# A change to a kernel

A Trainium2 kernel in raw Bass. Each change is traced through the code before it is run; then its result is given, and at the end why.

## The inputs

From the reference program:

~~~python
D_MODEL = 1024
BATCH = 1
SEQ = 256
DEPTH = 2
PLE_DIM = 256
HEAD_DIM = 64
SB_WIDTH = D_MODEL // 4
SB_HEADS = SB_WIDTH // HEAD_DIM
MLA_WIDTH = D_MODEL // 2
MLA_HEADS = MLA_WIDTH // HEAD_DIM
MLA_NOPE_DIM = 64
MLA_ROPE_DIM = 32
MLA_V_DIM = HEAD_DIM
MLA_Q_RANK = 384
MLA_KV_RANK = 256
CONV_WIDTH = D_MODEL // 4
CONV_K = 3
MIX_WIDTH = SB_WIDTH + MLA_WIDTH + CONV_WIDTH
IN_SIZES = (SB_WIDTH, SB_WIDTH, SB_WIDTH,
            MLA_Q_RANK, MLA_KV_RANK, MLA_ROPE_DIM,
            CONV_WIDTH, CONV_WIDTH, CONV_WIDTH)
IN_WIDTH = sum(IN_SIZES)
D_FF = 2816
Q_BLOCK = 128
ROPE_BASE = 10000.0
EPS = 1e-6
NEG_INF = -1e30
GRID_W = 64
CTX_LEN = 256
N_MIXERS = 4
ROPE_THETA = 10000.0
NORM_EPS = 1e-6
NEG_INF_2 = -1e30
DA_HEADS = D_MODEL // (2 * HEAD_DIM)
DA_V_DIM = 2 * HEAD_DIM
SWA_HEADS = D_MODEL // HEAD_DIM
SWA_KV_HEADS = 4
SWA_WINDOW = 128
GA_HEADS = D_MODEL // HEAD_DIM
GA_KV_HEADS = 4
NA_HEADS = D_MODEL // HEAD_DIM
NA_ROWS = 8
NA_COLS = 16
N_GROUPS = 4
def setup_inputs(seed=0):
    out = dict(first_inputs(seed))
    for name, value in second_inputs(seed + 1).items():
        if name != "x":
            out[name + "_2"] = value
    return out
def setup_inputs(seed=0):
    import zlib
    import numpy as np
    out = dict(_drawn_inputs(seed))
    spreads = {}
    factors = {'g_mla_q': 6.288,
     'g_mla_kv': 4.125,
     'g_ffn2_post': 2.867,
     'g_ple_pre': 3.799,
     'mod_b_2': 4.044,
     'norm1_g_2': 8.0,
     'norm2_g_2': 8.0,
     'a_lam_2': 5.555,
     'a_subln_g_2': 8.0,
     'b_sink_2': 8.0,
     'moe_router_g_b_2': 8.0,
     'moe_router_e_b_2': 8.0,
     'final_g_2': 2.887}
    for name, (base, spread) in spreads.items():
        noise = np.random.default_rng([zlib.crc32(name.encode()), seed]).standard_normal(out[name].shape)
        drawn = base * np.exp(spread * noise) if base else spread * noise
        out[name] = jnp.asarray(drawn.astype(out[name].dtype))
    for name, factor in factors.items():
        out[name] = (out[name] * factor).astype(out[name].dtype)
    return out
~~~

## The kernel

This version passes the check below. Parts that the changes do not touch are left out, as marked.

~~~python
from contextlib import ExitStack
import numpy as np
import concourse.bass as bass
from concourse import mybir
F32 = mybir.dt.float32
I32 = mybir.dt.int32
ALU = mybir.AluOpType
ACT = mybir.ActivationFunctionType
AX = mybir.AxisListType.X
ENG = mybir.EngineType
P = 128
D = 1024
KT = D // P
S = 256
# ... lines 15 to 20 left out
NE = 32
BLOCK = (32, 32)
LAM_INIT = 0.8 - 0.6
MAXROWS = 32 * NE + 2 * 2 * S
# ... lines 25 to 31 left out
    def up(self, *what):
        self.count[1] += self.each
        self.table[(self.name,) + what] = self.count[1]
        return self.sem, self.each
    def at(self, *what):
        return self.sem, self.known[(self.name,) + what] if self.known else 1
# ... lines 38 to 40 left out
    def last(self):
        return self.sem, self.n
SIGNALS = {
    "pe_setup": "setup_turned cols_turned", "pe_norm": "post_summed norm_summed", "pe_gate_up": "ffn_gu", "pe_down": "ffn_down",
    "pe_mod": "mod_product mod_turned", "pe_mixer": "mx_product mx_pe", "pe_ple": "ple_product ple_p_turned", "pe_tokens": "t_summed",
    "pe_project": "pr_tile pr_rot", "pe_values": "v_tile", "pe_attend": "sc_done tw_turned av_done", "pe_out": "o_turned out_tile",
# ... lines 47 to 53 left out
    "dve_tokens": "t_gain t_recip t_normed", "dve_project": "pr_cos pr_sin pr_out", "dve_values": "v_out_dve",
    "dve_attend": "sc_dve wt_dve tw_dve av_out_dve", "dve_out": "o_recip o_scaled out_added", "dve_router": "r_logits_out r_dve",
    "dve_moe": "moe_combined moe_added", "dve_rows": "xr_step", "dve_picked": "xs_step", "dve_final": "final_step",
    "pool_setup": "zeros_set upad_zero", "pool_squares": "squares conv_u", "pool_moe": "pool_ended", "pool_pairs": "xs_paired",
}
# ... lines 59 to 65 stand in the diff
def common_constants():
    sel = np.zeros((P, 2))
    for g in range(4):
        sel[32 * g, 0] = sel[32 * g + 1, 1] = 1
    return {"ident": np.eye(P), "ones": np.ones((P, P)), "sel": sel}
# ... lines 71 to 113 left out
    at, where = 0, {}
# ... lines 115 to 120 left out
class Kernel:
# ... lines 122 to 128 left out
        self.arena = stack.enter_context(nc.sbuf_tensor("arena", [P, ARENA], F32))
        self.ps = stack.enter_context(nc.psum_tensor("ps", [P, 8, BANK], F32))
# ... lines 131 to 150 left out
    def first_memory(self):
# ... lines 152 to 154 left out
        self.eps, self.zero = self.take(1), self.take(2)
        self.cols2 = self.take(2, P)
        self.mod = self.take(DEPTH * 48, 2)
# ... lines 158 to 194 left out
        self.ybuf = self.nc.dram_tensor("expert_out", [MAXROWS + 2 * P, D], F32).ap()
# ... lines 196 to 198 left out
        self.g1 = [C[:, l * KT:(l + 1) * KT] for l in range(DEPTH)]
        self.g2 = [C[:, (2 + l) * KT:(3 + l) * KT] for l in range(DEPTH)]
        self.gf, self.subln = C[:, 32:40], C[:, 56:57]
        a = self.a
        tmp = [t[:, 0, 0:P] for t in (self.cvb, self.cvc, self.cvh)]
        self.rows = [(self.rowst, [a[n].rearrange("l (k p) -> (l k) p", p=P) for n in GAINS]),
                     (tmp[0], [a["g_mla_q"].rearrange("l (k p) -> (l k) p", p=P), a["g_mla_kv"].rearrange("l (k p) -> (l k) p", p=P),
                               a["w_conv"].rearrange("l j (k p) -> (l j k) p", p=P)]),
                     (tmp[1], [a["norm1_g_2"].rearrange("l (k p) -> (l k) p", p=P), a["norm2_g_2"].rearrange("l (k p) -> (l k) p", p=P),
                               a["final_g_2"].rearrange("(k p) -> k p", p=P), a["c_2"].rearrange("o (k p) -> (o k) p", p=P),
                               a["c_ctx_2"].rearrange("(k p) -> k p", p=P), a["a_subln_g_2"]]),
# ... lines 210 to 215 left out
        self.slots2 = [self.take(4096) for _ in range(6)]
        self.const2 = self.constants("constants_const2", second_constants(), 1850)
        self.h2 = self.take(KT, 2 * S)
        self.Q, self.K, self.V = (self.take(KT, 2 * S) for _ in range(3))
        self.pad = self.arena[:, self.top:self.top + 4096]
        self.sqb = self.take(4, BANK)
        self.take(KT * S - 4 * BANK)
        self.rscale2 = self.take(S)
        self.pr2 = self.take(2, 2 * BANK)
        self.at = self.take(2, 4 * P)
        self.lnA = self.take(2, 2 * KT)
        self.st = self.take(4, 16)
        self.ss, self.sink = self.take(32), self.take(16)
# ... lines 229 to 231 left out
        self.Kflat = self.K.rearrange("p a b -> p (a b)")
# ... lines 233 to 239 left out
        at = (i * DEPTH + l) * KT
        return self.cols[:, at:at + KT]
    def gain_mla(self, l):
        at = P
        return self.cols[:, at + l * 3:at + l * 3 + 3], self.cols[:, at + 6 + l * 2:at + 6 + l * 2 + 2]
    def conv_w(self, l, i, j):
        at = P + 10 + (l * 3 + i) * 2 + j
        return self.cols[:, at:at + 1]
    def mod_col(self, l, which, k, s):
        at = l * 48 + which * 8 + k
        return self.mod[:, at, s:s + 1]
def sp_setup(k):
    sp, s, a = k.nc.sync, k.s, k.a
# ... lines 253 to 255 left out
    sp, s, a = k.nc.sync, k.s, k.a
# ... lines 257 to 261 left out
    for i, (dst, parts) in enumerate(k.rows):
# ... lines 263 to 306 left out
    V, s = k.nc.vector, k.s
# ... lines 308 to 320 left out
    V, s = k.nc.vector, k.s
# ... lines 322 to 325 left out
    V, s = k.nc.vector, k.s
    prod = k.cq[:, 1, 0:2 * 64].rearrange("p (a b) -> p a b", a=2)
    lv = k.lt.rearrange("p (a t) b -> p a t b", t=2)
    step = s["lam_step"]
# ... lines 330 to 341 left out
    V, s, t, R = k.nc.vector, k.s, k.rope_t, ROPE
    step = s["rope_step"]
# ... lines 344 to 389 left out
        last = pe.matmul(k.ps[:, 0, 0:S], k.c["ones"], k.sq[:, t, :], start=(t == 0), stop=(t == 7))
    last.then_inc(*s["post_summed"].up(l, name))
def dve_post_norm(k, l, name, y, gain):
    V, s, r = k.nc.vector, k.s, k.rscale[:, 0:S]
# ... lines 394 to 457 left out
    V, s, r = k.nc.vector, k.s, k.rscale[:, S:2 * S]
# ... lines 459 to 464 left out
    slot = (c + f) % 2
# ... lines 466 to 474 left out
    sp, s = k.nc.sync, k.s
# ... lines 476 to 480 left out
    sp, s = k.nc.sync, k.s
    wg, wu, wd = (k.a[n].rearrange("l (k p) f -> p (l k) f", p=P) for n in FFN_W[f])
    def gate_up(c):
        slot, g, u, _ = ffn_views(k, f, c)
# ... lines 485 to 487 left out
        slot, _, _, d = ffn_views(k, f, c)
# ... lines 489 to 512 left out
        slot, g, u, _ = ffn_views(k, f, T // 2)
# ... lines 514 to 527 left out
        slot, _, _, d = ffn_views(k, f, T // 2)
# ... lines 529 to 539 left out
        slot, g, u, _ = ffn_views(k, f, 0)
# ... lines 541 to 583 left out
        last = pe.matmul(k.ps[32 * g:32 * g + 32, bank, :], k.cs[:, t, :], k.mslots[slot][:, t, :], start=(t % 2 == 0), stop=(t % 2 == 1),
                         tile_position=(0, 32 * g), skip_group_check=True)
# ... lines 586 to 590 left out
        last = pe.matmul(k.ps[:, bank, at + 2 * q:at + 2 * q + 2], row[:, q * P:(q + 1) * P], k.c["sel"], start=True, stop=True, skip_group_check=True)
    last.then_inc(*s["mod_turned"].up(l, m))
def dve_modulation_out(k, l, m, bank, at):
    V, s = k.nc.vector, k.s
# ... lines 595 to 624 left out
    V, s = k.nc.vector, k.s
# ... lines 626 to 654 left out
SCORE_BANKS = (5, 0, 6, 4, 7, 1)
# ... lines 656 to 662 left out
def score_group(k, g):
    bank = SCORE_BANKS[g]
# ... lines 665 to 667 left out
def sp_mixer(k, l):
    sp, s, a = k.nc.sync, k.s, k.a
# ... lines 670 to 672 left out
        at, n = IN_AT[name]
# ... lines 674 to 698 left out
    rows = k.ybuf.rearrange("(n p) d -> p n d", p=P)
# ... lines 700 to 712 left out
    pe, s, c, ps, h = k.nc.tensor, k.s, k.c, k.ps, k.h
    done, on = s["mx_product"], s["mx_pe"]
# ... lines 715 to 724 left out
        for bank, name in enumerate(("q", "k")):
# ... lines 726 to 734 left out
        last = product("cq", j, k.banks(4, 2, S)[:, j, :], k.hu)
# ... lines 736 to 742 left out
        last = pe.matmul(ps[ROPE, 7, 0:S], w[:, t, 256:288], h[:, t, :], start=(t == 0), stop=(t == KT - 1), tile_position=(0, 64), skip_group_check=True)
# ... lines 744 to 746 left out
        last = pe.matmul(ps[:, 5, 0:S], c["ones"], k.sq[:, t, :], start=(t == 0), stop=(t == 2), skip_group_check=True)
# ... lines 748 to 753 left out
        last = pe.matmul(ps[:, 2 + hd % 2, (hd // 2) * P:(hd // 2 + 1) * P], k.sbk[r, hd // 2, P:S], k.sbq[r, hd // 2, P:S],
                         start=True, stop=True, skip_group_check=True)
# ... lines 756 to 758 left out
        last = pe.matmul(ps[:, 6, 0:S], c["ones"], k.sq[:, 3 + t, :], start=(t == 0), stop=(t == 1), skip_group_check=True)
# ... lines 760 to 833 left out
        at = 2 * (hd % 2) + hd // 2
        pe.matmul(ps[o, 3, (hd // 2) * S:(hd // 2 + 1) * S], k.sbv[:, 0, hd * 64:(hd + 1) * 64], az[:, at, 0:S], start=(hd // 2 == 0), stop=False, skip_group_check=True)
        last = pe.matmul(ps[o, 3, (hd // 2) * S + P:(hd // 2 + 1) * S], k.sbv[:, 1, hd * 64:(hd + 1) * 64], az[:, at, S:S + P],
                         start=False, stop=True, skip_group_check=True)
# ... lines 838 to 853 left out
        last = pe.matmul(ps[o, b, col + P:col + S], k.v[:, 1, hd * 64:(hd + 1) * 64], k.pt[:, hd, S:S + P], start=False, stop=True, skip_group_check=True)
# ... lines 855 to 868 left out
    act, s, ps = k.nc.scalar, k.s, k.ps
    up, on = s["mx_act"], s["mx_pe"]
# ... lines 871 to 890 left out
    act.activation(az, az, ACT.Exp, scale=-1.0).then_inc(*up.up())
    act.wait_ge(*up.last())
    act.activation(az, az, ACT.Ln, bias=1.0).then_inc(*up.up(l, "log"))
# ... lines 894 to 925 left out
def dve_mixer(k, l):
    V, s, c, ps = k.nc.vector, k.s, k.c, k.ps
    up, on = s["mx_dve"], s["mx_pe"]
# ... lines 929 to 982 left out
    scale = float((64 + 32) ** -0.5)
# ... lines 984 to 1028 left out
def sp_ple(k, l):
    sp, s, a = k.nc.sync, k.s, k.a
    wg = a["w_ple_gate"].rearrange("l (k p) f -> p (l k) f", p=P)
    wp = a["w_ple_proj"].rearrange("l (k p) f -> p (l k) f", p=P)
    rows = a["p"].rearrange("l a (t q) d -> q (l a t) d", q=P)
# ... lines 1034 to 1050 left out
    pe, s, ps = k.nc.tensor, k.s, k.ps
# ... lines 1052 to 1103 left out
    V, s = k.nc.vector, k.s
# ... lines 1105 to 1119 left out
def sp_chunk(k, n, slot, src, *before):
    sp, s = k.nc.sync, k.s
    for w in before:
        sp.wait_ge(*w)
    width = src.shape[1] * src.shape[2]
    dst = k.slots2[slot][:, 0:width].rearrange("p (a b) -> p a b", a=src.shape[1])
    sp.dma_start(dst, src).then_inc(*s[f"slot{slot}"].up("chunk", n))
def chunk_view(k, slot, width):
    return k.slots2[slot][:, 0:KT * width].rearrange("p (k f) -> p k f", k=KT)
def columns(w, at, n=512):
    return w.rearrange("(k p) f -> p k f", p=P)[:, :, at:at + n]
def pe_sums(k, tag, t, w):
    pe, s = k.nc.tensor, k.s
    pe.wait_ge(*s["t_squared"].at(tag, t))
    pe.matmul(k.ps[:, 7, 0:w], k.c["ones"], k.sqb[:, t % 4, 0:w], start=(t == 0), stop=(t == KT - 1), skip_group_check=True).then_inc(*s["t_summed"].up(tag, t))
def act_square(k, tag, t, w):
    act, s = k.nc.scalar, k.s
    if t >= 4:
        act.wait_ge(*s["t_summed"].at(tag, t - 4))
    act.activation(k.sqb[:, t % 4, 0:w], k.x[:, t, 0:w], ACT.Square).then_inc(*s["t_squared"].up(tag, t))
def act_modulated(k, tag, which, l, streams):
    act, s = k.nc.scalar, k.s
    r = k.at[:, 0, :]
    act.wait_ge(*s["t_summed"].at(tag, KT - 1))
    for st in streams:
        act.activation(r[:, st * S:(st + 1) * S], k.ps[:, 7, st * S:(st + 1) * S], ACT.Sqrt, scale=1.0 / D, bias=k.eps[:, 0:1]).then_inc(*s["t_root"].up(tag, st))
    for t in range(KT):
        for st in streams:
            H = k.h2[:, t, st * S:(st + 1) * S]
            act.wait_ge(*s["t_normed"].at(tag, t, st))
            act.activation(H, H, ACT.Identity, bias=k.mod_col(l, which, t, st)).then_inc(*s["t_made"].up(tag, t, st))
def dve_modulated(k, tag, which, l, streams):
    V, s = k.nc.vector, k.s
    gains = (k.g1 if which == 0 else k.g2)[l]
    r = k.at[:, 0, :]
    for st in streams:
        at = l * 48 + which * 8 + 8
        V.scalar_tensor_tensor(k.lnA[:, st, 0:KT], k.mod[:, at:at + 8, st], 1.0, gains, ALU.add, ALU.mult).then_inc(*s["t_gain"].up())
    V.wait_ge(*s["t_gain"].last())
    for st in streams:
        V.wait_ge(*s["t_root"].at(tag, st))
        V.reciprocal(r[:, st * S:(st + 1) * S], r[:, st * S:(st + 1) * S]).then_inc(*s["t_recip"].up())
    V.wait_ge(*s["t_recip"].last())
    for t in range(KT):
        for st in streams:
            c = slice(st * S, (st + 1) * S)
            V.scalar_tensor_tensor(k.h2[:, t, c], k.x[:, t, c], k.lnA[:, st, t:t + 1], r[:, c], ALU.mult, ALU.mult).then_inc(*s["t_normed"].up(tag, t, st))
def pe_project(k, tag, first, slots, ntok, tiles, dup=False, made=None, behind=None):
    pe, s = k.nc.tensor, k.s
    def rotate(j):
        pe.wait_ge(*s["pr_copied"].at(tag, j))
        if j >= 2:
            pe.wait_ge(*s["pr_sin"].at(tag, j - 2))
        elif behind:
            pe.wait_ge(*s["pr_sin"].at(behind, 6 + j))
        pe.matmul(k.ps[:, 4 + j % 2, 0:S], k.c["rotx"], k.pr2[:, j % 2, 0:S], start=True, stop=True, skip_group_check=True).then_inc(*s["pr_rot"].up(tag, j))
    n = tiles * 64 if dup else 512
    for j in range(tiles):
        slot = slots[j // 4]
        w = chunk_view(k, slot, n)
        if j % 4 == 0:
            pe.wait_ge(*s[f"slot{slot}"].at("chunk", first + j // 4))
        if j >= 4:
            pe.wait_ge(*s["pr_out"].at(tag, j - 4))
        elif behind:
            pe.wait_ge(*s["pr_out"].at(behind, 4 + j))
        halves = ((0, 64), (64, 64)) if dup else ((0, P),)
        for o, m in halves:
            c0 = j * 64 if dup else (j % 4) * P
            for t in range(KT):
                if made is not None and j == 0:
                    pe.wait_ge(*made[t])
                last = pe.matmul(k.ps[o:o + m, j % 4, 0:ntok], w[:, t, c0:c0 + m], k.h2[:, t, 0:ntok], start=(t == 0), stop=(t == KT - 1),
                                 tile_position=(0, o), skip_group_check=True)
        last.then_inc(*s["pr_tile"].up(tag, j))
        if j > 0:
# ... lines 1196 to 1222 stand in the diff
    for c in range(0, cols, 512):
        m = min(512, cols - c)
        slot = slots[c // 512]
        w = chunk_view(k, slot, m)
        pe.wait_ge(*s[f"slot{slot}"].at("chunk", first + c // 512))
# ... lines 1228 to 1234 left out
def act_values(k, tag, l, cols):
    act, s = k.nc.scalar, k.s
    for n in range(1, cols // min(512, cols) * 4, 2):
        m = min(512, cols)
        act.wait_ge(*s["v_tile"].at(tag, n))
        act.activation(k.vtok[l][:, n % 4, n // 4 * 512:n // 4 * 512 + m], k.ps[:, 6 + n % 2, 0:m], ACT.Copy).then_inc(*s["v_out_act"].up(tag, n))
# ... lines 1241 to 1358 left out
def dve_attend_b(k, items):
# ... lines 1360 to 1362 left out
    for n in range(N + 2):
        if n < N:
            st = k.st[:, n % 4, :]
            sink = k.sink[:, 2 * items[n][0]:2 * items[n][0] + 2]
# ... lines 1367 to 1446 left out
class Routing:
# ... lines 1448 to 1452 left out
    def choice_tiles(self):
        nt = self.nt
# ... lines 1455 to 1478 left out
    def step(self, name, g, i, per):
        return self.n[name].sem, g * per + i + 1
class Picked(Routing):
    def __init__(self, k, l):
# ... lines 1483 to 1499 left out
        self.yring = k.at.rearrange("p a b -> p (a b)")
# ... lines 1501 to 1507 stand in the diff
        self.numbers(l)
# ... lines 1509 to 1535 left out
def expert_slots(e):
    return ((2, 3, 4), (5, 0, 1), (6, 7, 9))[e % 3]
# ... lines 1538 to 1549 stand in the diff
    slot = (row_slots if l else expert_slots)(e)[i]
    w = k.a[f"moe_w_{name}_2"]
    if i < 2:
        src = w.rearrange("l e (p k) f -> p (l e) (k f)", p=P)[:, e + l * NE, :]
        dst = k.wslots[slot]
    else:
        q = P // BLOCK[l]
        src = w.rearrange("l e (q p j) d -> p (l e q) (j d)", q=q, p=P)[:, (e + l * NE) * q:(e + l * NE + 1) * q, :]
        dst = k.wslots[slot].rearrange("p (q d) -> p q d", q=q)
    sp.dma_start(dst, src).then_inc(*s[f"slot{slot}"].up("expert", l, e))
def sp_experts_rows(k, m, first):
    sp, s, l = k.nc.sync, k.s, m.l
    for p in range(3 * NE):
        sp.wait_ge(*(first[ROW_SLOTS[p]] if p < 10 else s["moe_ended"].at(l, "expert", (p - 10) // 3)))
        sp_expert_part(k, l, p // 3, p % 3)
def sp_experts(k, m, first):
    sp, s, l = k.nc.sync, k.s, m.l
    for e in range(NE):
        if e >= 3:
            sp.wait_ge(*s["moe_ended"].at(l, "expert", e - 3))
# ... lines 1570 to 1573 left out
def pe_count(k, m):
    pe, s, ps, c, l, nt = k.nc.tensor, k.s, k.ps, k.c, m.l, m.nt
# ... lines 1576 to 1584 left out
def dve_first_of(k, m, vals, n, mx, eq, oh):
    V, r, nt = k.nc.vector, k.s["r_dve"], m.nt
# ... lines 1587 to 1596 left out
def dve_choice(k, m):
    V, s, ps, c, l, nt, BL = k.nc.vector, k.s, k.ps, k.c, m.l, m.nt, m.BL
# ... lines 1599 to 1655 left out
def first_block(k, m, e, engine):
    nc, last = k.nc, MAXROWS // m.BL
    loaded = nc.values_load(m.ibase[0:1, e:e + 1], engines=(engine,), min_val=0, max_val=last, skip_runtime_bounds_check_because="sums of block counts")
    held = nc.alloc_registers(f"first_block{nc.next_id()}", engines=(engine,))
    nc.regs_alu(held, loaded, 0, op=ALU.max)
    return nc.snap(held, min_val=0, max_val=last)
# ... lines 1662 to 1752 left out
def act_project_picked(k, m):
# ... lines 1754 to 1775 left out
    act.activation(m.root.rearrange("p (t c) -> p t c", t=4)[:, :, 0], ps[:, 3, 144:148], ACT.Sqrt, scale=1.0 / D, bias=k.eps[:, 0:1]).then_inc(*s["xs_root"].up())
    act.activation(k.lnA[:, 0, KT:KT + 1], k.eps, ACT.Exp)
    act.wait_ge(*s["xs_turned"].at("root"))
    act.activation(m.rootT, ps[:, 1, 0:P], ACT.Copy).then_inc(*s["xs_row"].up())
def dve_project_picked(k, m):
    V, s = k.nc.vector, k.s
    for j in range(KT):
        V.wait_ge(*s["out_tile"].at(0, j))
        for st in range(2):
            X = k.x[:, j, st * S:(st + 1) * S]
# ... lines 1786 to 1789 left out
        if j == 1:
            V.wait_ge(*s["xs_prepared"].at("bias"))
            for st in range(2):
                last = V.tensor_tensor(m.bias2[:, st, :], k.ps[:, 3, 36 * st:36 * st + 36], m.bias, ALU.add)
            last.then_inc(*s["xs_step"].up("bias"))
def dve_picked_factors(k, m):
    V, s = k.nc.vector, k.s
# ... lines 1797 to 1803 stand in the diff
        V.tensor_tensor(m.shifts[:, st, :, :], k.c["ident"].unsqueeze(1).broadcast_to([P, KT, P]), shift.unsqueeze(2).broadcast_to([P, KT, P]), ALU.mult).then_inc(*r.up())
    V.wait_ge(*r.last())
    for st in range(2):
        V.tensor_reduce(m.wsum[:, 36 * st:36 * st + 36], m.wsh[:, st, :, :].rearrange("p k e -> p e k"), AX, ALU.add)
        V.tensor_tensor(m.wp[:, st, :, :], m.wr, m.gains[:, st, :].unsqueeze(2).broadcast_to([P, KT, 36]), ALU.mult)
    V.memset(m.root, 0.0)
    V.memset(m.zero, 0.0).then_inc(*r.up("factors"))
def act_router_picked(k, m):
# ... lines 1812 to 1814 left out
    for t, half in HALVES:
        act.wait_ge(*s["xs_shifted"].at(t, half))
        act.activation(permuted(m.rows[:, t, :], half), k.ps[:, HALF_BANKS[t, half], :].rearrange("p (j a b) -> p b j a", j=4, b=KT), ACT.Copy,
                       scale=m.r[:, t:t + 1]).then_inc(*s["xs_out"].up(t, half))
# ... lines 1819 to 1848 left out
def pe_experts_picked(k, m):
    pe, s, ps, l, BL, W, F = k.nc.tensor, k.s, k.ps, m.l, m.BL, m.W, m.F
# ... lines 1851 to 1856 left out
    for e in range(NE):
# ... lines 1858 to 1862 left out
        with pe.Fori(first_block(k, m, e, ENG.PE), first_block(k, m, e + 1, ENG.PE)) as g:
# ... lines 1864 to 1878 left out
            pe.wait_ge(*s[f"slot{sl[2]}"].at("expert", l, e))
            pe.wait_ge(*m.step("h_ready", g, 1, 1))
            pe.wait_ge(*m.step("y_ready", g, 0, 1))
# ... lines 1882 to 1886 left out
        pe.matmul(ps[0:32, 0, 511:512], k.c["ident"][:, 0:32], k.c["ident"][:, 0:1], start=True, stop=True, skip_group_check=True).then_inc(*s["moe_ended"].up(l, "expert", e))
def act_experts_picked(k, m):
    act, s, ps, l, BL, W = k.nc.scalar, k.s, k.ps, m.l, m.BL, m.W
    act.wait_ge(*s["r_dve"].at(l, "based"))
    act.wait_ge(*m.step("x_picked", 0, 1, 1))
    act.activation(m.xe, ps[:, 1, 0:256], ACT.Copy).then_inc(m.n["x_out"].sem, 1)
    for e in range(NE):
        with act.Fori(first_block(k, m, e, ENG.Activation), first_block(k, m, e + 1, ENG.Activation)) as g:
# ... lines 1895 to 1897 left out
            act.wait_ge(*m.step("x_picked", g, 2, 1))
            act.activation(m.xe, ps[:, 1, 0:256], ACT.Copy).then_inc(m.n["x_out"].sem, 1)
# ... lines 1900 to 1906 stand in the diff
    act.wait_ge(*m.step("y_out", g, 0, 64))
    for q in range(4):
        act.dma_start(k.ybuf[bass.ds(g * BL, BL), W * q:W * q + W], m.yring[BL * q:BL * q + BL, bass.ds(((g + 1) & 1) * W, W)]).then_inc(m.n["y_out"].sem, 16)
def dve_picked_turned(k, m, g):
    V = k.nc.vector
    V.wait_ge(*m.step("x_turned", g, 1, 1))
    V.tensor_copy(m.xeT.rearrange("p (h j) s -> p j h s", j=2), k.ps[:, 1, 256:512].rearrange("p (j h s) -> p j h s", j=2, h=4)).then_inc(m.n["x_ready"].sem, 1)
# ... lines 1914 to 1920 stand in the diff
    dve_weights(k, m)
    V.tensor_scalar(m.idest, m.dest, 32.0, None, ALU.add).then_inc(*r.up(l, "routed"))
    dve_picked_turned(k, m, 0)
    dve_places(k, m, 1)
    for e in range(NE):
        with V.Fori(first_block(k, m, e, ENG.DVE), first_block(k, m, e + 1, ENG.DVE)) as g:
# ... lines 1927 to 1934 left out
def pool_experts(k, m):
    pool, s, l = k.nc.gpsimd, k.s, m.l
# ... lines 1937 to 1977 stand in the diff
        slot = slots[j // 4]
        w = chunk_view(k, slot, 512)
        if j % 4 == 0:
            pe.wait_ge(*s[f"slot{slot}"].at("chunk", first + j // 4))
# ... lines 1982 to 2030 left out
def act_project_rows(k, m):
    act, s = k.nc.scalar, k.s
    act.activation(k.lnA[:, 0, KT:KT + 1], k.eps, ACT.Sqrt)
    for half in range(2):
        act.wait_ge(*s["xr_turned"].at(4 * half + 3))
        for t in range(2):
            if half or t:
                act.wait_ge(*s["xr_squared"].last())
            act.activation(m.junk, acc_bank(k, t, half), ACT.Square, accum_out=m.ss[:, t, half:half + 1]).then_inc(*s["xr_squared"].up(t, half))
        if half:
            act.wait_ge(*s["xr_step"].at("summed"))
            act.activation(m.r, m.r, ACT.Sqrt, scale=1.0 / D, bias=k.eps[:, 0:1]).then_inc(*s["xr_root"].up())
        for t in range(2):
            act.activation(token_rows(k, t, 2 * half, 2), acc_bank(k, t, half), ACT.Copy).then_inc(*s["xr_out"].up(t, half))
def dve_project_rows(k, m):
    V, s = k.nc.vector, k.s
    for j in range(KT):
        V.wait_ge(*s["out_tile"].at(1, j))
        X = k.x[:, j, 0:S]
        V.scalar_tensor_tensor(X, k.ps[:, j % 3, 0:S], k.mod_col(1, 2, j, 0), X, ALU.mult, ALU.add).then_inc(*s["out_added"].up(1, j))
# ... lines 2051 to 2054 left out
def dve_row_factors(k, m):
    V, s, c = k.nc.vector, k.s, m.c
# ... lines 2057 to 2064 stand in the diff
    V.wait_ge(*r.last())
    V.tensor_reduce(m.wsum, m.wsh.rearrange("p k e -> p e k"), AX, ALU.add).then_inc(*r.up())
    V.tensor_tensor(m.wp, m.wr, m.gain.unsqueeze(2).broadcast_to([P, KT, 36]), ALU.mult).then_inc(*r.up())
    V.tensor_tensor(m.stairs[:, 0, :].rearrange("p (a b) -> p a b", a=8), c["stair"].rearrange("p (a b) -> p a b", a=8),
                    m.gain.unsqueeze(2).broadcast_to([P, 8, 16]), ALU.mult).then_inc(*r.up())
    V.memset(m.zero, 0.0).then_inc(*r.up())
    V.tensor_tensor(m.gates, k.c["ident"].unsqueeze(1).broadcast_to([P, KT, P]), gate.unsqueeze(2).broadcast_to([P, KT, P]), ALU.mult).then_inc(*r.up("factors"))
def dve_row_factors_out(k, m):
# ... lines 2073 to 2075 left out
    V.tensor_tensor(m.bias2, k.ps[:, 3, 0:36], m.bias, ALU.add).then_inc(*r.up())
    V.tensor_copy(m.cols.rearrange("p i k -> p (i k)"), k.ps[:, 3, 64:80]).then_inc(*r.up())
    V.tensor_copy(m.gate5, k.ps[:, 3, 128:384]).then_inc(*r.up("factors_out"))
def act_router_rows(k, m):
    act, s, l = k.nc.scalar, k.s, m.l
    act.wait_ge(*s["r_logits"].at(l))
    act.dma_start(final_gain(k), k.a["final_g_2"].rearrange("(o u c) -> o u c", o=1, u=4).broadcast_to([P, 4, 256])).then_inc(*s["gain_in"].up())
# ... lines 2083 to 2088 left out
def dve_router_rows(k, m):
    V, s, ps, nt = k.nc.vector, k.s, k.ps, m.nt
# ... lines 2091 to 2105 left out
def pe_pick(k, m, bank=1):
    for t in range(2):
        for q in range(4):
            rows = token_rows(k, t, 0, 4).rearrange("p u (r v c) -> p v c u r", v=4, c=2)[:, q, :, :, :]
# ... lines 2110 to 2122 left out
def pe_experts_rows(k, m):
    pe, s, ps, l, BL, W, F = k.nc.tensor, k.s, k.ps, m.l, m.BL, m.W, m.F
# ... lines 2125 to 2169 left out
    total = first_block(k, m, NE, ENG.PE)
# ... lines 2171 to 2213 left out
def dve_turned(k, m, g):
    V = k.nc.vector
    gain, shift = (m.cols[:, i, :].rearrange("p (h j) -> p j h", j=2).unsqueeze(3).broadcast_to([P, 2, 4, 32]) for i in range(2))
    X = m.xeT.rearrange("p (h j) s -> p j h s", j=2)
# ... lines 2218 to 2276 left out
def sp_program(k, ms, out):
# ... lines 2278 to 2286 left out
    sp.wait_ge(*s["zeroed"].at(1, D // 2))
# ... lines 2288 to 2290 left out
    for n in range(6):
        sp_chunk(k, n, n, columns(w, 512 * n))
    w = a["a_w_o_2"][0]
    sp_chunk(k, 6, 0, columns(w, 0), s["pr_tile"].at("q0", 3))
    sp_chunk(k, 7, 1, columns(w, 512), s["pr_tile"].at("q0", 7))
    sp_experts(k, ms[0], {2: s["pr_tile"].at("k0", 3), 3: s["pr_tile"].at("k0", 7), 4: s["v_tile"].at("v0", 3), 5: s["v_tile"].at("v0", 7),
                          0: s["out_tile"].at(0, 3), 1: s["out_tile"].at(0, 7), 6: s["xs_shifted"].at(*HALVES[-1]), 7: s["xs_shifted"].at(*HALVES[-1]), 9: s["out_tile"].at(0, 7)})
    w = a["b_w_qkv_2"][0]
# ... lines 2299 to 2308 stand in the diff
    sp_final(k, out)
def pe_program(k, ms):
# ... lines 2311 to 2323 left out
    pe.wait_ge(*s["pr_out"].at("k0", 7))
# ... lines 2325 to 2327 left out
    pe_attention_a_end(k)
    pe.wait_ge(*s["o_out"].at(7))
# ... lines 2330 to 2340 stand in the diff
    pe.wait_ge(*s["v_out_act"].at("v1", 3))
    pe_attend(k, 1, items_b())
    pe.wait_ge(*s["av_out_act"].at(1, 15))
    pe_project_rows(k, ms[1], 12, (0, 1), k.h2)
# ... lines 2345 to 2347 left out
def act_program(k, ms):
# ... lines 2349 to 2362 left out
    act.wait_ge(*s["zeroed"].at(1, D // 2))
    act.activation(k.lnA[:, 0, KT:KT + 1], k.eps, ACT.Sqrt)
    for t in range(KT):
        act_square(k, "a0", t, 2 * S)
    act_modulated(k, "a0", 0, 0, (0, 1))
    act_project(k, "q0", k.Q, 2 * S, 8)
    act_project(k, "k0", k.K, 2 * S, 8, behind="q0")
# ... lines 2370 to 2390 stand in the diff
    act_project_rows(k, ms[1])
    act_router_rows(k, ms[1])
    act_experts_rows(k, ms[1])
    act_final(k)
def dve_program(k, ms):
# ... lines 2396 to 2403 left out
    V.wait_ge(*s["zeroed"].at(1, D // 2))
    dve_modulated(k, "a0", 0, 0, (0, 1))
    V.wait_ge(*s["const2"].at())
    dve_project(k, "q0", k.Q, 2 * S, 8)
    dve_project(k, "k0", k.K, 2 * S, 8)
    dve_values(k, "v0", 0, D)
    dve_attend_a(k, items_a())
    dve_attention_a_end(k)
# ... lines 2412 to 2421 stand in the diff
    dve_attend_b(k, items_b())
# ... lines 2423 to 2466 left out
~~~

## The check

Each version is built for the chip and then run in the instruction-level simulator with its race detector on. The run must end, and the outputs must be finite and agree with the reference within bounds. A version can fail by a data race, a semaphore race, a deadlock, NaN or inf, wrong values, a read of memory that it has not written, or a refusal by the build. The simulator fills memory that was never written with NaN and refuses most reads of bytes that still belong to an earlier tile. The race detector takes semaphore waits and drains, with what follows from them, as order. Queue order serves between TensorE's matmuls and transposes, except in the row-tile case below; on another engine it does not order a compute instruction's write after an earlier compute instruction's read, whatever the distance. It also counts as data races, when nothing orders them, two engines on one PSUM bank and 32-partition quadrant, reads included; two matmuls from different row tiles of one tiling mode into one bank and quadrant; and two Pool instructions in which different Q7 cores both read or both write the same 16 partitions, the cores being counted from each operand's start partition. A wait on an engine's compute instruction covers its earlier compute instructions. Most reads of SBUF or PSUM bytes last written under another tensor's name are refused, padding included.

## Change 1, to the kernel above

~~~diff
--- before.py
+++ after.py
@@ -59,7 +59,7 @@
 LOADS = """
 const0 const1 const2 pos_in x_in ctx_in rows0 rows1 rows2 rows3 lam_in
 arrive0 arrive1 arrive2 arrive3 arrive_uq arrive_ukv p_in mod_in0 mod_in1 zeroed
-slot0 slot1 slot2 slot3 slot4 slot5 slot6 slot7 slot8 slot9 const3 gain_in sink_in router_in gathered0 gathered1 gathered2 gathered3 stored
+slot0 slot1 slot2 slot3 slot4 slot5 slot6 slot7 slot8 slot9 const30 const31 gain_in sink_in router_in0 router_in1 gathered0 gathered1 gathered2 gathered3 stored stored_last
 """.split()
 PICKED_BLOCKS = "picks x_picked x_out x_turned x_ready gated silu hidden h_turned h_ready down y_ready y_out".split()
 ROW_BLOCKS = "picks x_picked x_out x_turned x_ready gated silu hidden h_turned h_ready down y_ready puts puts_turned puts_out half_put".split()
@@ -1196,27 +1196,31 @@
             rotate(j - 1)
     rotate(tiles - 1)
 def act_project(k, tag, dst, ntok, tiles, behind=None):
+    for j in range(tiles):
+        act_project_tile(k, tag, dst, ntok, j, behind)
+def act_project_tile(k, tag, dst, ntok, j, behind=None):
     act, s = k.nc.scalar, k.s
+    act.wait_ge(*s["pr_tile"].at(tag, j))
+    if j >= 2:
+        act.wait_ge(*s["pr_out"].at(tag, j - 2))
+    elif behind:
+        act.wait_ge(*s["pr_out"].at(behind, 6 + j))
+    act.activation(k.pr2[:, j % 2, 0:S], k.ps[:, j % 4, 0:S], ACT.Copy).then_inc(*s["pr_copied"].up(tag, j))
+    if ntok > S:
+        act.activation(dst[:, j, S:2 * S], k.ps[:, j % 4, S:2 * S], ACT.Copy).then_inc(*s["pr_copied"].up(tag, j, "ctx"))
+def dve_project(k, tag, dst, ntok, tiles):
     for j in range(tiles):
-        act.wait_ge(*s["pr_tile"].at(tag, j))
-        if j >= 2:
-            act.wait_ge(*s["pr_out"].at(tag, j - 2))
-        elif behind:
-            act.wait_ge(*s["pr_out"].at(behind, 6 + j))
-        act.activation(k.pr2[:, j % 2, 0:S], k.ps[:, j % 4, 0:S], ACT.Copy).then_inc(*s["pr_copied"].up(tag, j))
-        if ntok > S:
-            act.activation(dst[:, j, S:2 * S], k.ps[:, j % 4, S:2 * S], ACT.Copy).then_inc(*s["pr_copied"].up(tag, j, "ctx"))
-def dve_project(k, tag, dst, ntok, tiles):
+        dve_project_tile(k, tag, dst, ntok, j)
+def dve_project_tile(k, tag, dst, ntok, j):
     V, s = k.nc.vector, k.s
-    for j in range(tiles):
-        tmp = k.pr2[:, j % 2, 0:S]
-        V.wait_ge(*(s["pr_copied"].at(tag, j, "ctx") if ntok > S else s["pr_copied"].at(tag, j)))
-        V.tensor_tensor(dst[:, j, 0:S], k.ps[:, j % 4, 0:S], k.c["cosx"], ALU.mult).then_inc(*s["pr_cos"].up(tag, j))
-        V.wait_ge(*s["pr_rot"].at(tag, j))
-        V.tensor_tensor(tmp, k.ps[:, 4 + j % 2, 0:S], k.c["sinx"], ALU.mult).then_inc(*s["pr_sin"].up(tag, j))
-        V.wait_ge(*s["pr_cos"].last())
-        V.wait_ge(*s["pr_sin"].last())
-        V.tensor_tensor(dst[:, j, 0:S], dst[:, j, 0:S], tmp, ALU.add).then_inc(*s["pr_out"].up(tag, j))
+    tmp = k.pr2[:, j % 2, 0:S]
+    V.wait_ge(*(s["pr_copied"].at(tag, j, "ctx") if ntok > S else s["pr_copied"].at(tag, j)))
+    V.tensor_tensor(dst[:, j, 0:S], k.ps[:, j % 4, 0:S], k.c["cosx"], ALU.mult).then_inc(*s["pr_cos"].up(tag, j))
+    V.wait_ge(*s["pr_rot"].at(tag, j))
+    V.tensor_tensor(tmp, k.ps[:, 4 + j % 2, 0:S], k.c["sinx"], ALU.mult).then_inc(*s["pr_sin"].up(tag, j))
+    V.wait_ge(*s["pr_cos"].last())
+    V.wait_ge(*s["pr_sin"].last())
+    V.tensor_tensor(dst[:, j, 0:S], dst[:, j, 0:S], tmp, ALU.add).then_inc(*s["pr_out"].up(tag, j))
 def pe_values(k, tag, first, slots, cols):
     pe, s = k.nc.tensor, k.s
     n = 0
@@ -1501,7 +1505,7 @@
         self.wsh = K[:, 3072:3648].rearrange("p (s k e) -> p s k e", s=2, k=KT)
         self.shift_rows = k.pad[:, 2048:4096].rearrange("p (s d) -> p s d", s=2)
         self.rows = k.hflat.rearrange("p (t d) -> p t d", t=4)
-        self.g2 = k.Kflat.rearrange("p (t d) -> p t d", t=4)
+        self.g1, self.g2 = k.slots2[0].rearrange("p (t d) -> p t d", t=4), k.Kflat.rearrange("p (t d) -> p t d", t=4)
         self.n = {n: Signal(k, f"picked_{n}", [k.stack.enter_context(k.nc.semaphore(f"picked_{n}")), 0]) for n in PICKED_BLOCKS}
 class Rows(Routing):
     def __init__(self, k, l):
@@ -1538,12 +1542,12 @@
 ROW_SLOTS = (2, 3, 4, 5, 7, 9, 6, 0, 1, 8)
 def row_slots(e):
     return [ROW_SLOTS[(3 * e + i) % 10] for i in range(3)]
-def act_router_load(k, m):
-    act, a, l, s = k.nc.scalar, k.a, m.l, k.s["router_in"]
-    act.dma_start(m.wr[:, :, 0:4], a["moe_router_g_2"][l].rearrange("(k p) e -> p k e", p=P)).then_inc(*s.up())
-    act.dma_start(m.wr[:, :, 4:36], a["moe_router_e_2"][l].rearrange("(k p) e -> p k e", p=P)).then_inc(*s.up())
-    act.dma_start(m.bias[:, 0:4], a["moe_router_g_b_2"][l:l + 1, :].broadcast_to([P, 4])).then_inc(*s.up())
-    act.dma_start(m.bias[:, 4:36], a["moe_router_e_b_2"][l:l + 1, :].broadcast_to([P, 32])).then_inc(*s.up(l))
+def router_load(k, queue, m):
+    a, l, s = k.a, m.l, k.s[f"router_in{m.l}"]
+    queue.dma_start(m.wr[:, :, 0:4], a["moe_router_g_2"][l].rearrange("(k p) e -> p k e", p=P)).then_inc(*s.up())
+    queue.dma_start(m.wr[:, :, 4:36], a["moe_router_e_2"][l].rearrange("(k p) e -> p k e", p=P)).then_inc(*s.up())
+    queue.dma_start(m.bias[:, 0:4], a["moe_router_g_b_2"][l:l + 1, :].broadcast_to([P, 4])).then_inc(*s.up())
+    queue.dma_start(m.bias[:, 4:36], a["moe_router_e_b_2"][l:l + 1, :].broadcast_to([P, 32])).then_inc(*s.up(l))
 def sp_expert_part(k, l, e, i):
     sp, s = k.nc.sync, k.s
     name = ("gate", "up", "down")[i]
@@ -1797,7 +1801,7 @@
     r = s["xs_step"]
     for st in range(2):
         V.scalar_tensor_tensor(m.gains[:, st, :], k.mod[:, 32:40, st], 1.0, k.g2[0], ALU.add, ALU.mult).then_inc(*r.up("gains"))
-    V.wait_ge(*s["router_in"].at(0))
+    V.wait_ge(*s["router_in0"].at(0))
     for st in range(2):
         shift = k.mod[:, 24:32, st]
         V.tensor_tensor(m.wsh[:, st, :, :], m.wr, shift.unsqueeze(2).broadcast_to([P, KT, 36]), ALU.mult)
@@ -1900,7 +1904,12 @@
             act_store_rows(k, m, g)
             act.wait_ge(*m.step("down", g, 1, 1))
             act.activation(m.yring[:, bass.ds((g & 1) * W, W)], ps[:, 3, 0:W], ACT.Copy).then_inc(m.n["y_ready"].sem, 1)
-    act_store_rows(k, m, first_block(k, m, NE, ENG.Activation))
+    act_store_last(k, m, first_block(k, m, NE, ENG.Activation))
+def act_store_last(k, m, g):
+    act, BL, W = k.nc.scalar, m.BL, m.W
+    act.wait_ge(*m.step("y_ready", g, 0, 1))
+    for q in range(4):
+        act.dma_start(k.ybuf[bass.ds(g * BL, BL), W * q:W * q + W], m.yring[BL * q:BL * q + BL, bass.ds(((g + 1) & 1) * W, W)]).then_inc(*k.s["stored_last"].up(q))
 def act_store_rows(k, m, g):
     act, BL, W = k.nc.scalar, m.BL, m.W
     act.wait_ge(*m.step("y_ready", g, 0, 1))
@@ -1914,7 +1923,7 @@
 def dve_experts_picked(k, m):
     V, s, ps, l, F = k.nc.vector, k.s, k.ps, m.l, m.F
     r = s["r_dve"]
-    V.wait_ge(*s["const3"].at(0))
+    V.wait_ge(*s["const30"].at(0))
     V.tensor_copy(m.at_pick, m.dest).then_inc(*r.up())
     V.wait_ge(*r.last())
     dve_places(k, m, 0, wait=False)
@@ -1937,41 +1946,165 @@
     pool.wait_ge(*s["r_dve"].at(l, "based"))
     total = first_block(k, m, NE, ENG.Pool)
     pool.wait_ge(*s["moe_ended"].at(l, "expert", NE - 1))
-    pool.wait_ge(*m.step("y_out", total + 1, 0, 64))
+    pool.wait_ge(*m.step("y_out", total, 0, 64))
+    pool.wait_ge(*s["stored_last"].at(3))
     pool.tensor_tensor(m.nb, m.nb, m.nb, ALU.add).then_inc(*s["pool_ended"].up(l))
     for t in range(m.nt):
-        for i, home in enumerate((m.rows, m.g2)):
+        for i, home in enumerate((m.g1, m.g2)):
             pool.indirect_dma_start(home[:, t, :], None, k.ybuf, bass.IndirectOffsetOnAxis(ap=m.idest[:, i, t:t + 1], axis=0)).then_inc(*s[f"gathered{t}"].up(l, i))
-def act_combine(k, m):
+def act_weigh(k, m, t):
     act, s, l = k.nc.scalar, k.s, m.l
-    act.wait_ge(*s["pool_ended"].at(l))
-    for t in range(m.nt):
-        act.wait_ge(*s[f"gathered{t}"].at(l, 1))
-        act.activation(m.rows[:, t, :], m.rows[:, t, :], ACT.Copy, scale=m.w[:, 0, t:t + 1]).then_inc(*s["moe_weighed"].up(l, t))
-def dve_combine(k, m):
-    V, s, l, nt = k.nc.vector, k.s, m.l, m.nt
-    V.wait_ge(*s["pool_ended"].at(l))
-    for t in range(-1, nt):
-        if t + 1 < nt:
-            V.wait_ge(*s["moe_weighed"].at(l, t + 1))
-            V.scalar_tensor_tensor(m.rows[:, t + 1, :], m.g2[:, t + 1, :], m.w[:, 1, t + 1:t + 2], m.rows[:, t + 1, :], ALU.mult, ALU.add).then_inc(*s["moe_combined"].up(l, t + 1))
-        for n in (2 * t, 2 * t + 1) if t >= 0 else ():
-            V.wait_ge(*s["moe_turned"].at(l, n))
-            for j in range(4):
-                i = 4 * (n % 2) + j
-                X = k.x[:, i, t * P:(t + 1) * P]
-                last = V.scalar_tensor_tensor(X, k.ps[:, n % 4, j * P:(j + 1) * P], k.mod_col(l, 5, i, t // 2), X, ALU.mult, ALU.add)
-            last.then_inc(*s["moe_added"].up(l, n))
-def pe_combine(k, m):
+    act.wait_ge(*s[f"gathered{t}"].at(l, 1))
+    act.activation(m.g1[:, t, :], m.g1[:, t, :], ACT.Copy, scale=m.w[:, 0, t:t + 1]).then_inc(*s["moe_weighed"].up(l, t))
+def dve_weigh(k, m, t):
+    V, s, l = k.nc.vector, k.s, m.l
+    V.wait_ge(*s["moe_weighed"].at(l, t))
+    V.scalar_tensor_tensor(m.g1[:, t, :], m.g2[:, t, :], m.w[:, 1, t:t + 1], m.g1[:, t, :], ALU.mult, ALU.add).then_inc(*s["moe_combined"].up(l, t))
+def pe_turn_results(k, m, t, g, bank):
     pe, s, l = k.nc.tensor, k.s, m.l
-    for n in range(2 * m.nt):
-        t, g = n // 2, n % 2
-        pe.wait_ge(*s["moe_combined"].at(l, t))
-        if n >= 4:
-            pe.wait_ge(*s["moe_added"].at(l, n - 4))
-        for j in range(4):
-            last = pe.transpose(k.ps[:, n % 4, j * P:(j + 1) * P], m.rows[:, t, (4 * g + j) * P:(4 * g + j + 1) * P], k.c["ident"])
-        last.then_inc(*s["moe_turned"].up(l, n))
+    pe.wait_ge(*s["moe_combined"].at(l, t))
+    for j in range(4):
+        last = pe.transpose(k.ps[:, bank, j * P:(j + 1) * P], m.g1[:, t, (4 * g + j) * P:(4 * g + j + 1) * P], k.c["ident"])
+    last.then_inc(*s["moe_turned"].up(l, t, g))
+def dve_add_results(k, m, t, g, bank):
+    V, s, l = k.nc.vector, k.s, m.l
+    V.wait_ge(*s["moe_turned"].at(l, t, g))
+    for j in range(4):
+        i = 4 * g + j
+        X = k.x[:, i, t * P:(t + 1) * P]
+        last = V.scalar_tensor_tensor(X, k.ps[:, bank, j * P:(j + 1) * P], k.mod_col(l, 5, i, t // 2), X, ALU.mult, ALU.add)
+    last.then_inc(*s["moe_added"].up(l, t, g))
+def act_square_part(k, m, t, g):
+    act, s, l = k.nc.scalar, k.s, m.l
+    act.wait_ge(*s["moe_added"].at(l, t, g))
+    act.activation(k.sqb[:, (2 * t + g) % 4, :].rearrange("p (j c) -> p j c", j=4), k.x[:, 4 * g:4 * g + 4, t * P:(t + 1) * P], ACT.Square).then_inc(*s["t_squared"].up("a1", t, g))
+def pe_sum_part(k, t, g, bank):
+    pe, s = k.nc.tensor, k.s
+    pe.wait_ge(*s["t_squared"].at("a1", t, g))
+    for j in range(4):
+        last = pe.matmul(k.ps[:, bank, 0:P], k.c["ones"], k.sqb[:, (2 * t + g) % 4, j * P:(j + 1) * P], start=(g == 0 and j == 0), stop=(g == 1 and j == 3), skip_group_check=True)
+    last.then_inc(*s["t_summed"].up("a1", t, g))
+def act_root_part(k, t, bank):
+    act, s = k.nc.scalar, k.s
+    act.wait_ge(*s["t_summed"].at("a1", t, 1))
+    act.activation(k.at[:, 0, t * P:(t + 1) * P], k.ps[:, bank, 0:P], ACT.Sqrt, scale=1.0 / D, bias=k.eps[:, 0:1]).then_inc(*s["t_root"].up("a1", t))
+def dve_factor_part(k, t):
+    V, s = k.nc.vector, k.s
+    r = k.at[:, 0, t * P:(t + 1) * P]
+    V.wait_ge(*s["t_root"].at("a1", t))
+    V.reciprocal(r, r).then_inc(*s["t_recip"].up("a1", t))
+def act_shift_stream(k, t, st):
+    act, s = k.nc.scalar, k.s
+    H = k.h2[:, t, st * S:(st + 1) * S]
+    act.wait_ge(*s["t_normed"].at("a1", t, st))
+    act.activation(H, H, ACT.Identity, bias=k.mod_col(1, 0, t, st)).then_inc(*s["t_made"].up("a1", t, st))
+def dve_norm_stream(k, t, st):
+    V, s = k.nc.vector, k.s
+    c = slice(st * S, (st + 1) * S)
+    V.scalar_tensor_tensor(k.h2[:, t, c], k.x[:, t, c], k.lnA[:, st, t:t + 1], k.at[:, 0, c], ALU.mult, ALU.mult).then_inc(*s["t_normed"].up("a1", t, st))
+def pe_queries_between(k, m):
+    pe, s = k.nc.tensor, k.s
+    for t in range(2):
+        for g in range(2):
+            pe_turn_results(k, m, t, g, 2 * t + g)
+    for t in range(2):
+        for g in range(2):
+            pe_sum_part(k, t, g, 6 + t)
+    for j in range(KT):
+        w = chunk_view(k, (2, 3)[j // 4], 512)
+        if j % 4 == 0:
+            pe.wait_ge(*s[f"slot{(2, 3)[j // 4]}"].at("chunk", 8 + j // 4))
+        if j >= 4:
+            pe.wait_ge(*s["pr_out"].at("q1", j - 4))
+        for t in range(KT):
+            if j == 0:
+                pe.wait_ge(*s["t_made"].at("a1", t, 0))
+            last = pe.matmul(k.ps[:, j % 4, 0:S], w[:, t, (j % 4) * P:(j % 4 + 1) * P], k.h2[:, t, 0:S], start=(t == 0), stop=(t == KT - 1), skip_group_check=True)
+        last.then_inc(*s["pr_tile"].up("q1", j))
+        if j > 0:
+            pe_rotate_queries(k, j - 1)
+        if j == 1:
+            pe_turn_results(k, m, 2, 0, 6)
+            pe_turn_results(k, m, 2, 1, 7)
+        if j == 2:
+            for g in range(2):
+                pe.wait_ge(*s["moe_added"].at(0, 2, g))
+                pe_turn_results(k, m, 3, g, 6 + g)
+        if j == 4:
+            pe.wait_ge(*s["moe_added"].at(0, 3, 1))
+            for t in (2, 3):
+                for g in range(2):
+                    pe_sum_part(k, t, g, 4 + t)
+    pe_rotate_queries(k, KT - 1)
+def pe_rotate_queries(k, j):
+    pe, s = k.nc.tensor, k.s
+    pe.wait_ge(*s["pr_copied"].at("q1", j))
+    if j >= 2:
+        pe.wait_ge(*s["pr_sin"].at("q1", j - 2))
+    pe.matmul(k.ps[:, 4 + j % 2, 0:S], k.c["rotx"], k.pr2[:, j % 2, 0:S], start=True, stop=True, skip_group_check=True).then_inc(*s["pr_rot"].up("q1", j))
+def act_queries_between(k, m):
+    act, s = k.nc.scalar, k.s
+    act.activation(k.lnA[:, 0, KT:KT + 1], k.eps, ACT.Sqrt)
+    act.wait_ge(*s["pool_ended"].at(0))
+    act_weigh(k, m, 0)
+    act_weigh(k, m, 1)
+    for t in range(2):
+        for g in range(2):
+            act_square_part(k, m, t, g)
+    for t in range(2):
+        act_root_part(k, t, 6 + t)
+    for t in range(KT):
+        act_shift_stream(k, t, 0)
+    act_weigh(k, m, 2)
+    act_weigh(k, m, 3)
+    for j in range(KT):
+        act_project_tile(k, "q1", k.Q, S, j)
+        if j == 2:
+            for t in (2, 3):
+                for g in range(2):
+                    act_square_part(k, m, t, g)
+        if j == 4:
+            for t in (2, 3):
+                act_root_part(k, t, 4 + t)
+        if j == 5:
+            act_shift_stream(k, 0, 1)
+            act_shift_stream(k, 1, 1)
+        if j >= 6:
+            for t in range(3 * j - 16, 3 * j - 13):
+                act_shift_stream(k, t, 1)
+def dve_queries_between(k, m):
+    V, s = k.nc.vector, k.s
+    V.wait_ge(*s["pool_ended"].at(0))
+    for st in range(2):
+        V.scalar_tensor_tensor(k.lnA[:, st, 0:KT], k.mod[:, 56:64, st], 1.0, k.g1[1], ALU.add, ALU.mult).then_inc(*s["t_gain"].up())
+    dve_weigh(k, m, 0)
+    dve_weigh(k, m, 1)
+    for t in range(2):
+        for g in range(2):
+            dve_add_results(k, m, t, g, 2 * t + g)
+    V.wait_ge(*s["t_gain"].last())
+    for t in range(2):
+        dve_factor_part(k, t)
+    V.wait_ge(*s["t_recip"].last())
+    for t in range(KT):
+        dve_norm_stream(k, t, 0)
+    dve_weigh(k, m, 2)
+    dve_weigh(k, m, 3)
+    for j in range(KT):
+        dve_project_tile(k, "q1", k.Q, S, j)
+        if j < 2:
+            for g in range(2):
+                dve_add_results(k, m, 2 + j, g, 6 + g)
+        if j == 4:
+            for t in (2, 3):
+                dve_factor_part(k, t)
+            V.wait_ge(*s["t_recip"].last())
+        if j == 5:
+            dve_norm_stream(k, 0, 1)
+            dve_norm_stream(k, 1, 1)
+        if j >= 6:
+            for t in range(3 * j - 16, 3 * j - 13):
+                dve_norm_stream(k, t, 1)
 def pe_project_rows(k, m, first, slots, src):
     pe, s, ps = k.nc.tensor, k.s, k.ps
     for j in range(KT):
@@ -2057,8 +2190,8 @@
     r = s["xr_step"]
     shift, scale, gate = (k.mod[:, 48 + 8 * i:56 + 8 * i, 0] for i in (3, 4, 5))
     V.scalar_tensor_tensor(m.gain, scale, 1.0, k.g2[1], ALU.add, ALU.mult).then_inc(*r.up())
-    V.wait_ge(*s["router_in"].at(1))
-    V.wait_ge(*s["const3"].at(1))
+    V.wait_ge(*s["router_in1"].at(1))
+    V.wait_ge(*s["const31"].at(1))
     V.tensor_tensor(m.wsh, m.wr, shift.unsqueeze(2).broadcast_to([P, KT, 36]), ALU.mult).then_inc(*r.up())
     V.tensor_tensor(m.stairs[:, 1, :].rearrange("p (a b) -> p a b", a=8), c["stair"].rearrange("p (a b) -> p a b", a=8),
                     shift.unsqueeze(2).broadcast_to([P, 8, 16]), ALU.mult).then_inc(*r.up())
@@ -2299,10 +2432,13 @@
     sp_chunk(k, 8, 2, columns(w, 0), s["moe_ended"].at(0, "expert", 30))
     sp_chunk(k, 9, 3, columns(w, 512))
     sp_chunk(k, 10, 4, columns(w, D, S))
-    sp_chunk(k, 11, 5, columns(w, D + S, S), s["moe_ended"].at(0, "expert", 31))
+    sp_chunk(k, 11, 5, columns(w, D + S, S), s["gathered1"].at(0, 1))
     w = a["b_w_o_2"][0]
-    sp_chunk(k, 12, 0, columns(w, 0))
+    sp_chunk(k, 12, 0, columns(w, 0), s["moe_turned"].at(0, 3, 1))
     sp_chunk(k, 13, 1, columns(w, 512))
+    sp.dma_start(k.sink, a["b_sink_2"].broadcast_to([P, 16])).then_inc(*s["sink_in"].up())
+    router_load(k, sp, ms[1])
+    sp.dma_start(*ms[1].const3).then_inc(*s["const31"].up(1))
     done, probs_read = s["sc_done"].at(1, 15), s["tw_turned"].at(1, 15, 1)
     sp_experts_rows(k, ms[1], {2: s["pr_tile"].at("q1", 3), 3: s["pr_tile"].at("q1", 7), 4: s["pr_tile"].at("k1", 3), 5: s["v_tile"].at("v1", 3),
                                7: done, 9: done, 6: probs_read, 0: s["out_tile"].at(1, 3), 1: s["out_tile"].at(1, 7), 8: s["out_tile"].at(1, 7)})
@@ -2330,11 +2466,8 @@
     pe_project_picked(k, ms[0], 6, (0, 1), k.Q)
     pe_count(k, ms[0])
     pe_experts_picked(k, ms[0])
-    pe_combine(k, ms[0])
-    for t in range(KT):
-        pe_sums(k, "a1", t, 2 * S)
-    pe_project(k, "q1", 8, (2, 3), S, 8, made=[s["t_made"].at("a1", t, 1) for t in range(KT)])
-    pe_project(k, "k1", 10, (4,), 2 * S, 4, dup=True, behind="q1")
+    pe_queries_between(k, ms[0])
+    pe_project(k, "k1", 10, (4,), 2 * S, 4, dup=True, made=[s["t_made"].at("a1", t, 1) for t in range(KT)], behind="q1")
     pe_values(k, "v1", 11, (5,), S)
     pe.wait_ge(*s["pr_out"].at("k1", 3))
     pe.wait_ge(*s["v_out_dve"].at("v1", 2))
@@ -2370,21 +2503,12 @@
     act_values(k, "v0", 0, D)
     act_attend_a(k, items_a())
     act_attention_a_end(k)
-    act_router_load(k, ms[0])
-    act.dma_start(*ms[0].const3).then_inc(*s["const3"].up(0))
+    router_load(k, act, ms[0])
+    act.dma_start(*ms[0].const3).then_inc(*s["const30"].up(0))
     act_project_picked(k, ms[0])
     act_router_picked(k, ms[0])
     act_experts_picked(k, ms[0])
-    act_combine(k, ms[0])
-    act.activation(k.lnA[:, 0, KT:KT + 1], k.eps, ACT.Sqrt)
-    act.wait_ge(*s["moe_added"].at(0, 7))
-    for t in range(KT):
-        act_square(k, "a1", t, 2 * S)
-    act_modulated(k, "a1", 0, 1, (0, 1))
-    act.dma_start(k.sink, k.a["b_sink_2"].broadcast_to([P, 16])).then_inc(*s["sink_in"].up())
-    act_router_load(k, ms[1])
-    act.dma_start(*ms[1].const3).then_inc(*s["const3"].up(1))
-    act_project(k, "q1", k.Q, S, 8)
+    act_queries_between(k, ms[0])
     act_project(k, "k1", k.K, 2 * S, 4, behind="q1")
     act_values(k, "v1", 1, S)
     act_attend_b(k, items_b())
@@ -2412,10 +2536,7 @@
     dve_project_picked(k, ms[0])
     dve_router_picked(k, ms[0])
     dve_experts_picked(k, ms[0])
-    dve_combine(k, ms[0])
-    V.wait_ge(*s["moe_added"].last())
-    dve_modulated(k, "a1", 0, 1, (0, 1))
-    dve_project(k, "q1", k.Q, S, 8)
+    dve_queries_between(k, ms[0])
     dve_project(k, "k1", k.K, 2 * S, 4)
     dve_values(k, "v1", 1, S)
     V.wait_ge(*s["sink_in"].at())
~~~

### Trace

1. Hunks in order.
   - LOADS: `const3` becomes `const30`/`const31`, `router_in` becomes `router_in0`/`router_in1`, and `stored_last` is new.
   - `act_project` and `dve_project` are split into per-tile functions with the same bodies.
   - `Picked`: new view `g1` on `slots2[0]`.
   - `router_load` takes a queue, with one semaphore per layer.
   - `dve_picked_factors` waits on `router_in0`.
   - The final store becomes `act_store_last`, counting on `stored_last`.
   - `dve_experts_picked` waits on `const30`.
   - Pool waits and gather targets change. The combine, the norm and the q1 projection become `*_queries_between`: banks 0-7, `sqb`, `at`, `h2`, `pr2`, `Q`, `K`.
   - `dve_row_factors` waits on the renamed signals.
   - SP: new waits for chunks 11 and 12; sink, router and const loads move to SP.
   - The PE, ACT and DVE programs call the new functions.

2. Last store. `step` gives g*per+i+1. The old wait `step("y_out", total + 1, 0, 64)` is 64(total+1)+1 after total+1 stores of 64, so the count carries an initial 1. Now total stores use `y_out`, giving 64·total+1, and the new wait `step("y_out", total, 0, 64)` asks exactly that. `stored_last` receives four increments of 16, and `at(3)` is 64, the full sum.

3. Does dropping the `y_out` wait before the last store expose a buffer? Store total-1 may still be in flight. It reads ring half total&1 and writes rows (total-1)·BL. The last store reads half (total+1)&1 and writes rows from total·BL. The activation that filled the latter half came after the in-loop wait for stores up to total-2. Its result is covered by the `y_ready` wait. Bytes are disjoint.

4. Gather target. `g1` covers 4·1024 = 4096 floats of slot 0. `expert_slots(31)` is (5, 0, 1) because 31 % 3 = 1. Pool waits for `moe_ended` of expert 31 before it gathers. Chunk 12 overwrites slot 0 only after `moe_turned(0,3,1)`, the last PE read of `g1`; that read follows both weighings. Chunk 13 into slot 1 follows on SP. Chunk 11 into slot 5 waits for `gathered1` = 32, which needs both gathers and hence Pool's wait. Chunks 8-10 use expert 30's slots (2, 3, 4), as waited.

5. Semaphores whose DMAs now come from two queues: the router and const loads of layer 0 stay on ACT and those of layer 1 are on SP. Separate names keep one queue's completions from meeting the other's wait. `router_load` builds `router_in{m.l}`, matching both reads, and `up(l)` matches `at(0)` and `at(1)`.

6. Start of the combine. ACT's table-warming activation writes only `lnA[:,0,8]`; DVE's gains occupy columns 0:8. ACT and DVE wait for `pool_ended`, after `stored_last`, so `at`, which holds `yring`, is free. ACT scales `g1[t]` after `gathered{t}` reaches both increments; DVE adds `g2[t]` after `moe_weighed`. PE waits for `moe_combined`.

7. Banks for t=0,1: transposes go to 0, 1, 2, 3 and sums to 6 and 7. Earlier ACT accesses precede `moe_weighed`, which DVE waits for before `moe_combined`, and earlier DVE accesses precede `moe_combined`, each in its own engine's queue, and a wait covers earlier instructions. Each sum group has eight matmuls: `start` at g=0, j=0 and `stop` at g=1, j=3, alone in its bank.

8. Banks 6 and 7 are reused for t=2. PE waits for `moe_combined(0,2)`. DVE produces that after `dve_factor_part` of 0 and 1, which wait for `t_root`, so ACT has read both sums. For t=3, PE waits for `moe_added(0,2,g)`. For the sums at j=4 it waits for `moe_added(0,3,1)`, which covers g=0. `act_root_part(k, t, 4 + t)` reads 6 and 7 for t=2,3. pe_values returns to them only after k1, whose `made` waits follow those roots.

9. Tile banks in q1: tile 0 waits for `t_made("a1",t,0)`, whose chain follows all DVE reads of banks 0-3. Tiles 4-7 wait for `pr_out(j-4)`; DVE had waited for ACT's copy as well. Rotations use banks 4 and 5 behind `pr_sin(j-2)`. k1 tile j waits for `pr_out("q1",4+j)`, the last user of bank j. No collision results.

10. Does DVE read its own fresh `x` without a wait? `dve_norm_stream` for stream 0 follows waits on `t_root` 0 and 1, which lead back through `t_summed` and `t_squared` to `moe_added`. Stream 1 uses the same chain through t=2,3. `t_recip.last()` is awaited in both phases, and `t_gain.last()` once. The Trainium skill's "VectorE: DVE Perf Modes" says a same-engine read after write needs such a wait; these supply it.

11. `sqb` slots are (2t+g)%4. t=2,3 reuse 0-3 after ACT's `act_root_part` waited for `t_summed("a1",1,1)`, which covers all earlier PE reads. `at` uses columns 0:256 for stream 0 and 256:512 for stream 1. `pr2` follows `pr_out(j-2)`.

12. Deadlock walk.
   - j=0: DVE needs rotation 0, issued after PE tile 1. PE then turns t=2, and DVE adds it.
   - j=2: PE issues tile 2 and rotation 1, waits for the t=2 additions and turns t=3. DVE adds t=3 after its tile 1, which rotation 1 released.
   - ACT squares t=2,3 after its copy of tile 2. PE's rotation 2 needs only that copy; rotation 3 needs copy 3, which follows the squares, whose inputs are already obtainable.
   - j=4: PE sums after rotation 3. ACT roots after copy 4, so rotation 4 is not held by the roots.
   - j=5: ACT copies tile 5 before waiting for the norms; DVE needs rotation 5, released by that copy.
   - j=6: ACT shifts 2-4 after copy 6; DVE norms 2-4 after tile 6. At j=7, ACT copies tile 7, then shifts 5-7.
   - The range 3j-16..3j-14 gives 2-4 and 5-7, so with 0 and 1 all eight are made. No cycle.

13. SP: chunks 8 and 9 are issued before the new waits, so q1 has both weight blocks. `gathered1` does not depend on later SP work. Chunk 12 waits for a transpose made at PE j=2, needing only chunk 8. No cycle there either.

14. `h2` is rewritten for stream 0 before t=2,3 are weighed. `m.rows` is on `k.hflat`, 4096 floats, whose definition is left out; moving results to `g1` makes that harmless, as PE's picks ended before `pool_ended`. After the gathers, `K` is next written in k1, after every read of `g2`.

15. Do `m.w` or `m.idest` lie in `sqb`, now written before gathers 2 and 3 need finish? `pad` covers `sqb`, but the placement of those numbers is left out. Likewise `ms[1].wr`, `bias` and `const3` are now loaded while `sqb` and `at` are live, and their homes are left out. `sink` is its own `take(16)`. No printed line shows an overlap; this stays the open risk.

16. Values: gains use `mod[:,56:64]` = 48+8 for layer 1, the shift is `mod_col(1,0,t,st)`, and the gate is `mod_col(0,5,i,t//2)`, as in the old functions. Each sum covers 8 blocks of 128 features with scale 1/D. Arithmetic is unchanged apart from order.

17. No fault follows from the printed lines. The riskiest new access is the reuse of banks 6 and 7 across roots, transposes and sums, closed by `moe_combined(0,2)` behind `t_root` and by `moe_added`. The forecast is a pass, with the hidden placement of layer 1's router tensors and layer 0's routing numbers as the chief doubt, which would show as a data race.

Verdict before the run: it passes the check (chance of passing: 73 in 100).

### Result

The version passed the check. It also gave the right result on a Trainium2 chip.

## Why change 1 passed

A near version failed with a data race:

~~~text
RaceCondition: Single-core race (core 0)
WRITE(arena) without proper synchronization with prior op READ(arena) which is PE instruction #8734, but this WRITE is only synchronized with PE instructions through #8716. The current op is SDMA packets on HWDGE queue of SP (qSPDynamicHW) engines 0,1,2,3,4,5,6,7,8,9,10,11,12,13,14,15 (#314 on engine 0).
Prior Instruction I-10193 :  PE Matmult wait:S[dve_moe]>=7 out=[dt.float32@ps_set+3072:[[4096, 128], [1, 128]]] in=[dt.float32@arena_set:[[53200, 128], [1, 128]], dt.float32@arena_set+6857:[[53200, 128], [1, 128]]] start_tensor_calc=True stop_tensor_calc=True is_transpose=True tile_size=(128, 128) tile_position=(0, 0) 
[cut]
~~~

From that version to this one:

~~~diff
--- before.py
+++ after.py
@@ -2435,5 +2435,5 @@
     sp_chunk(k, 11, 5, columns(w, D + S, S), s["gathered1"].at(0, 1))
     w = a["b_w_o_2"][0]
-    sp_chunk(k, 12, 0, columns(w, 0), s["moe_combined"].at(0, 3))
+    sp_chunk(k, 12, 0, columns(w, 0), s["moe_turned"].at(0, 3, 1))
     sp_chunk(k, 13, 1, columns(w, 512))
     sp.dma_start(k.sink, a["b_sink_2"].broadcast_to([P, 16])).then_inc(*s["sink_in"].up())
~~~

The easiest place to break is slot 0. The change puts the first gather into it: `self.g1` is `k.slots2[0]` seen as four tiles of 1024 floats. PE transposes those tiles. SP later loads chunk 12 over the same 4096 floats, through `sp_chunk(k, 12, 0, ...)`.

The passing line waits for `s["moe_turned"].at(0, 3, 1)`. That signal rises on the last transpose of `m.g1`, and PE works in order, so every earlier transpose is covered. Chunk 13 and later SP work follow that wait.

The near version waited for `moe_combined` at (0, 3). DVE raises this after weighing tile 3 and before its first query tile. PE turns tile 2 only after query tile 1 and tile 3 only after query tile 2, so nothing made those reads finish first.

The message fits. The DMA on SP's queue writes `arena`, unordered with a PE transpose that waits for `dve_moe` >= 7 and writes `ps_set+3072`, which is bank 6. DVE's count reaches 7 at two combines, four additions and the third combine, so the reader is likely tile 2, group 0. The message does not name the chunk; chunk 12 is the only differing line.

The rule comes from the code and the message: the DMA must wait for the last reader, not for the writer of the data.

The trace in hindsight. The forecast was right. Step 4 decided it: chunk 12 enters slot 0 only after `moe_turned(0,3,1)`, the last PE read of `g1`. Step 17 ranked banks 6 and 7 as riskiest; the near version broke at step 4's place.

Step 12 is false in "PE's rotation 2 needs only that copy": `pe_rotate_queries` also waits for `pr_sin` of tile 0 when j is 2. That signal is already reachable, so no cycle appears.

Step 2's "initial 1" was inferred from the old wait; no printed line sets it. Step 15 left open where the routing numbers and the layer 1 router, bias and constant tensors lie; the simulator's pass settles that no race was reported there. The chip run shows a right result only for that run.

To carry over. When gathered data moves into a buffer that a later DMA reloads, check that the reload waits for the last engine that reads the data, here the PE transposes, and not for the step that finished producing it.
